# A change to a kernel

A Trainium2 kernel in Tile for eight cores. Each change is traced through the code before it is run; then its result is given, and at the end why.

## The inputs

From the reference program:

~~~python
D_MODEL = 1024
BATCH = 1
SEQ = 1024
DEPTH = 2
D_MIX = D_MODEL
N_MIXERS = 4
D_GROUP = D_MIX // N_MIXERS
MLA_HEADS = 4
MLA_Q_RANK = D_MODEL // 4
MLA_KV_RANK = D_MODEL // 8
MLA_NOPE = 64
MLA_ROPE = 32
MLA_V = D_GROUP // MLA_HEADS
ROPE_THETA = 10000.0
CONV_WIDTH = 3
CONV_CH = D_GROUP
POOL_WINDOWS = (2, 4, 8, 16)
POOL_GROUPS = len(POOL_WINDOWS)
POOL_CH = D_GROUP // POOL_GROUPS
SWA_HEADS = 4
SWA_KV_HEADS = 2
SWA_HEAD_DIM = D_GROUP // SWA_HEADS
SWA_WINDOW = 128
BLOCK = 128
D_FF = -(-8 * D_MODEL // (3 * 256)) * 256
RMS_EPS = 1e-6
IN_SPLITS = (MLA_Q_RANK, MLA_KV_RANK, MLA_ROPE,
             CONV_CH, CONV_CH, CONV_CH,
             D_GROUP,
             SWA_HEADS * SWA_HEAD_DIM,
             SWA_KV_HEADS * SWA_HEAD_DIM,
             SWA_KV_HEADS * SWA_HEAD_DIM)
D_IN = sum(IN_SPLITS)
kernel_name = "hybrid_parallel_mla_conv_pool_swa"
_drawn_inputs = setup_float32
def setup_float32(seed: int = 0) -> dict:
    key = jax.random.key(0)
    ks = jax.random.split(key, 17)
    f32 = jnp.float32
    def dense(k, shape, fan_in):
        return jax.random.normal(k, shape, f32) * fan_in ** -0.5
    def gain(k, shape):
        return 1.0 + 0.05 * jax.random.normal(k, shape, f32)
    return {
        "x": jax.random.normal(ks[0], (BATCH, SEQ, D_MODEL), f32),
        "attn_norm": gain(ks[1], (DEPTH, D_MODEL)),
        "w_in": dense(ks[2], (DEPTH, D_MODEL, D_IN), D_MODEL),
        "mla_q_norm": gain(ks[3], (DEPTH, MLA_Q_RANK)),
        "w_uq": dense(ks[4], (DEPTH, MLA_Q_RANK, MLA_HEADS * (MLA_NOPE + MLA_ROPE)), MLA_Q_RANK),
        "mla_kv_norm": gain(ks[5], (DEPTH, MLA_KV_RANK)),
        "w_ukv": dense(ks[6], (DEPTH, MLA_KV_RANK, MLA_HEADS * (MLA_NOPE + MLA_V)), MLA_KV_RANK),
        "conv_w": dense(ks[7], (DEPTH, CONV_WIDTH, CONV_CH), CONV_WIDTH),
        "pool_w": dense(ks[8], (DEPTH, POOL_GROUPS, POOL_CH, POOL_CH), POOL_CH),
        "pool_scale": gain(ks[9], (DEPTH, D_GROUP)),
        "swa_sinks": 0.5 * jax.random.normal(ks[10], (DEPTH, SWA_HEADS), f32),
        "mix_norm": gain(ks[11], (DEPTH, D_MIX)),
        "w_o": dense(ks[12], (DEPTH, D_MIX, D_MODEL), D_MIX),
        "ffn_norm": gain(ks[13], (DEPTH, D_MODEL)),
        "w_gate_up": dense(ks[14], (DEPTH, D_MODEL, 2 * D_FF), D_MODEL),
        "w_down": dense(ks[15], (DEPTH, D_FF, D_MODEL), D_FF),
        "final_norm": gain(ks[16], (D_MODEL,)),
    }
def setup_float32(seed=0):
    import zlib
    import numpy as np
    out = dict(_drawn_inputs(seed))
    spreads = {}
    factors = {'mla_q_norm': 2.682}
    for name, (base, spread) in spreads.items():
        noise = np.random.default_rng([zlib.crc32(name.encode()), seed]).standard_normal(out[name].shape)
        drawn = base * np.exp(spread * noise) if base else spread * noise
        out[name] = __import__('jax').numpy.asarray(drawn.astype(out[name].dtype))
    for name, factor in factors.items():
        out[name] = (out[name] * factor).astype(out[name].dtype)
    return out
def setup_inputs():
    return {k: jnp.asarray(v).astype(jnp.bfloat16) for k, v in setup_float32(0).items()}
~~~

## The kernel

This version passes the check below. Parts that the changes do not touch are left out, as marked.

~~~python
import math
from contextlib import ExitStack, contextmanager
import ml_dtypes
import numpy as np
import concourse.bass as bass
import concourse.replica_groups as rg
import concourse.tile as tile
from concourse import mybir
F32 = mybir.dt.float32
BF16 = mybir.dt.bfloat16
ALU = mybir.AluOpType
ACTF = mybir.ActivationFunctionType
AX = mybir.AxisListType
POOL = mybir.EngineType.Pool
ENGINES = [mybir.EngineType.PE, mybir.EngineType.DVE, mybir.EngineType.Activation, mybir.EngineType.Pool, mybir.EngineType.SP]
DEP = mybir.DependencyInfo(mybir.DependencyClass.Sync, mybir.DependencyReason.DATA)
L, S, D, DIN, DFF = 2, 1024, 1024, 1952, 2816
EPS = 1e-6
NEG = -1e30
GROUPS = [list(range(8))]
# ... lines 21 to 26 stand in the diff
    return {
        "x": (None, ("core_a", "core_b", "hbm"), None),
        "w_down": (None, "hbm", None),
    }
def _bf(a):
    return np.ascontiguousarray(np.asarray(a, dtype=np.float32).astype(ml_dtypes.bfloat16))
def _tables():
    inv = 1.0 / (10000.0 ** (np.arange(0, 32, 2, dtype=np.float32) / 32))
    ang = np.arange(S, dtype=np.float32)[:, None] * inv[None, :].astype(np.float32)
    c, s = np.cos(ang), np.sin(ang)
    tokc = np.concatenate([c, c], 1)
    toks = np.concatenate([-s, s], 1)
    tok = np.concatenate([tokc, toks], 1).astype(np.float32).reshape(8, 128, 64)
    ct = np.tile(tokc.T, (4, 1)).reshape(128, 8, 128).transpose(1, 0, 2)
    st = np.tile(toks.T, (4, 1)).reshape(128, 8, 128).transpose(1, 0, 2)
    rot = np.ascontiguousarray(np.concatenate([ct, st], 2), dtype=np.float32)
# ... lines 43 to 51 left out
    for b in range(8):
        ok = (dist >= 0) & (dist < 128) & (b * 128 + k >= 0)
        for h in range(4):
            sl = 2.0 ** (-8.0 * (h + 1) / 4)
            bias[b, :, h] = np.where(ok, -sl * dist, NEG)
    band = np.zeros((8, 128, 2, 4, 128), np.float32)
    t = np.arange(128)[None, :]
    for b in range(8):
        for half in range(2):
            src = (np.arange(128) - (128 if half == 0 else 0))[:, None]
            if half == 0 and b == 0:
                continue
            for g, w in enumerate((2, 4, 8, 16)):
                cnt = np.minimum(b * 128 + t + 1, w)
                m = np.where((src <= t) & (src > t - w), 1.0 / cnt, 0.0)
                band[b, :, half, g] = m - (src == t)
    halo = np.ones((8, 128, 1), np.float32)
    halo[0] = 0.0
    f32t = np.ascontiguousarray(np.concatenate([tok, rot, halo], 2))
    return f32t, _bf(mask), _bf(bias.reshape(8, 128, 1024)), _bf(band.reshape(8, 128, 1024)), _bf(np.eye(128))
def _route(arm, r, me=None):
    base = arm.logical - arm.logical % 8
    src = rg.logical_to_physical_core_id(arm.logical if me is None else base + me, 0)
    dst = rg.logical_to_physical_core_id(base + r, 0)
    to = rg.CoreAddress.from_physical(dst)
    return to.pnc, to.rid, rg.get_dma_mask_from_physical(src, dst)
# ... lines 78 to 81 left out
def kernel(tc: tile.TileContext, ins: dict, outs: list) -> None:
# ... lines 83 to 85 left out
    t_mask = nc.inline_tensor(mask_np, name="t_mask")
# ... lines 87 to 91 left out
    V, A, P, T, SP = nc.vector, nc.scalar, nc.gpsimd, nc.tensor, nc.sync
    w_in, w_o, wgu, wd = ins["w_in"], ins["w_o"], ins["w_gate_up"], ins["w_down"]
    with ExitStack() as es:
        const = es.enter_context(tc.tile_pool(name="const", bufs=1))
        wpool = es.enter_context(tc.tile_pool(name="wpool", bufs=1))
        fpool = es.enter_context(tc.tile_pool(name="fpool", bufs=1))
        act = es.enter_context(tc.tile_pool(name="act", bufs=1))
        act2 = es.enter_context(tc.tile_pool(name="act2", bufs=2))
        small = es.enter_context(tc.tile_pool(name="small", bufs=4))
        ps = es.enter_context(tc.tile_pool(name="ps", bufs=2, space=bass.MemoryType.PSUM))
        es.enter_context(tc.manual_schedule(engines=set(ENGINES)))
        inflight = []
        def bulk(out, in_):
# ... lines 105 to 107 left out
            inflight.append(d.ins.name)
# ... lines 109 to 114 left out
        def load_mix(l, between):
            r = w_in[l].rearrange("(k p) c -> p k c", p=128)
            b = wpool.tile([128, 8, 768], BF16, name="wb")
            c = wpool.tile([128, 8, 768], BF16, name="wc", tag="wc")
            for t, c0, src in ((b, 256, KS), (None, 0, 0), (c, 256, UC), (c, 0, GC), (c, 512, UP), (b, 0, QS), (b, 512, GB)):
                if t is None:
                    between()
                    continue
                for k in (0, 4):
                    bulk(t[:, k:k + 4, c0:c0 + 256], r[:, k:k + 4, src:src + 256])
            return b, c
        def load_wo(l):
            w = wpool.tile([128, 8, D], BF16, name="wo", tag="wc")
# ... lines 128 to 131 left out
        gus, dns = {}, {}
        def load_gu(l, c):
            fts = CHUNKS[c]
# ... lines 135 to 140 left out
            gus[c] = gu
        def load_dn(l, c):
            fts = CHUNKS[c]
            dn = fpool.tile([128, len(fts), D], BF16, name=f"dn{c}")
# ... lines 145 to 147 left out
            dns[c] = dn
        wuq, wukv = [], []
        def load_up(l):
            t = act.tile([128, 2, 384], BF16, name="wuq")
            SP.dma_start(out=t[:], in_=ins["w_uq"][l].rearrange("(k p) c -> p k c", p=128))
            wuq.append(t)
            t = const.tile([128, 512], BF16, name="wukv")
            SP.dma_start(out=t[:], in_=ins["w_ukv"][l])
            wukv.append(t)
        def load_poolw(l, eng):
            for g in range(4):
                lo = (g % 2) * 64
                eng.dma_start(out=poolz[lo:lo + 64, g // 2, lo:lo + 64], in_=ins["pool_w"][l, g])
        x_bf = act.tile([128, D], BF16, name="x_bf", tag="rec0")
        SP.dma_start(out=x_bf[:], in_=ins["x"][0, :, :])
        eye = const.tile([128, 128], BF16, name="eye")
        SP.dma_start(out=eye[:], in_=t_eye[:, :])
# ... lines 165 to 169 left out
        P.dma_start(out=tf[:], in_=t_f32[bass.ds(pid, 1), :, :].rearrange("o p f -> (o p) f"))
        tokC, tokS = tf[:, 0:32], tf[:, 32:64]
# ... lines 172 to 175 left out
        P.dma_start(out=gkv[:], in_=ins["mla_kv_norm"][:, :].partition_broadcast(128))
        P.dma_start(out=gq[:], in_=ins["mla_q_norm"][:, :].partition_broadcast(128))
# ... lines 178 to 181 left out
        P.dma_start(out=rows[0:12, :], in_=ins["conv_w"][:, :, :].rearrange("l w (t c) -> (l w t) c", c=128))
        P.dma_start(out=rows[12:16, :], in_=ins["pool_scale"][:, :].rearrange("l (t c) -> (l t) c", c=128))
        P.dma_start(out=rows[16:32, :], in_=ins["mix_norm"][:, :].rearrange("l (t c) -> (l t) c", c=128))
        maskt = const.tile([128, S], BF16, name="maskt")
        biast = const.tile([128, 4, 256], BF16, name="biast")
        band = const.tile([128, 2, 4, 128], BF16, name="band")
        wb, wc = load_mix(0, lambda: bulk(maskt[:], t_mask[bass.ds(pid, 1), :, :].rearrange("o p f -> (o p) f")))
        bulk(band[:], t_band[bass.ds(pid, 1), :, :].rearrange("o p (s g t) -> (o p) s g t", s=2, g=4))
# ... lines 190 to 194 left out
        fing = const.tile([128, D], BF16, name="fing")
        ones = const.tile([128, 128], BF16, name="ones")
        V.memset(ones[:], 1.0)
        neghalf = const.tile([128, 1], F32, name="neghalf")
        V.memset(neghalf[:], -0.5)
# ... lines 200 to 205 left out
        x = const.tile([128, D], F32, name="x")
        eyef = const.tile([128, 128], F32, name="eyef")
        wqr = const.tile([128, 2, 2, 128], BF16, name="wqr")
        cdiag = const.tile([128, 3, 2, 128], BF16, name="cdiag")
        def prep_qr(l):
            src = wuq[l][:].rearrange("p k (h e) -> p k h e", h=4)
            for k in range(2):
                d0 = wqr[:, k, 0, :].rearrange("p (h e) -> p h e", h=4)
                d1 = wqr[:, k, 1, :].rearrange("p (h e) -> p h e", h=4)
                P.tensor_copy(d0[:], src[:, k, :, 64:96])
                P.tensor_copy(d1[:, :, 0:16], src[:, k, :, 80:96])
                P.tensor_copy(d1[:, :, 16:32], src[:, k, :, 64:80])
        def prep_uk(l):
            pt = ps.tile([128, 2, 128], BF16, name="pt", tag="t")
            for h in range(4):
                b = (h % 2) * 64
                T.transpose(pt[b:b + 64, h // 2, :], wukv[l][:, h * 128:h * 128 + 64], eye[:])
            for h in range(4):
                b = (h % 2) * 64
                A.copy(wukT[b:b + 64, h, :], pt[b:b + 64, h // 2, :])
        def prep_conv(l):
            for w in range(3):
                for i in range(2):
                    c = l * 6 + w * 2 + i
                    P.tensor_scalar(cdiag[:, w, i, :], eye[:], par[:, c:c + 1], None, ALU.mult)
        def rstd_of(ssq, n):
            t = small.tile([128, 1], F32, name="rs_t")
            V.tensor_scalar(t[:], ssq, 1.0 / n, EPS, ALU.mult, ALU.add)
# ... lines 234 to 254 stand in the diff
            A.activation(h[:, 512:1024], src[:, 512:1024], ACTF.Copy, scale=r[:])
            for i in range(2):
                pt = ps.tile([128, 4, 128], BF16, name="pt", tag="t")
                for k in range(4):
                    T.transpose(pt[:, k, :], h[:, i * 512 + k * 128:i * 512 + (k + 1) * 128], eye[:])
                gc = gcol[:, g + i * 4:g + i * 4 + 4].unsqueeze(2).to_broadcast([128, 4, 128])
                V.tensor_tensor(hT[:, i * 4:i * 4 + 4, :], pt[:], gc, ALU.mult)
            return hT
        @contextmanager
        def remote(dst, ring=False):
            with tc.collective(replica_groups=GROUPS, shared_outs=[dst], sems=1, alternate_barrier_sems=ring) as cc:
                yield cc
        def send_to(cc, dst, src, to, eight=False):
            (recv,) = cc.sems
            for arm in tc.SwitchCoreId([POOL], n=128):
                pnc, rid, m = _route(arm, to(arm.logical % 8))
                cc.remote_dma(dst, src, remote_sem=recv, pid=pnc, routing_id=rid, dma_engine_mask=_eight(m) if eight else m)
            cc.wait_inc(recv, 8 if eight else 16, acquire=[dst])
        sc = 1.0 / math.sqrt(96.0)
# ... lines 274 to 281 stand in the diff
                c = 16 + l * 8 + gi * 2 + t
                return par[:, c:c + 1]
            def proj(dst, w, c0):
                for k in range(8):
# ... lines 286 to 295 stand in the diff
                for k in range(8):
                    T.matmul(pcq[:], hT[:, k, :], wa[:, k, 0:256], start=(k == 0), stop=(k == 7))
                mine = act2.tile([128, 384], BF16, name="mine")
# ... lines 299 to 310 stand in the diff
                ssq = small.tile([128, 1], F32, name="ssq")
                A.activation(junk[:], pcq[:], ACTF.Square, accum_out=ssq[:])
                ptc = ps.tile([128, 128], BF16, name="pt", tag="t")
                T.transpose(ptc[:], mine[:, 128:256], eye[:])
                ptk = ps.tile([128, 128], BF16, name="pt", tag="t")
                T.transpose(ptk[:], krn[:].rearrange("p h e -> p (h e)"), eye[:])
                V.tensor_copy(mine[:, 0:128], ptc[:])
                A.copy(mine[:, 256:384], ptk[:])
# ... lines 319 to 328 stand in the diff
                A.copy(par[:], pp[:, 0:32])
                prep_uk(0)
            cqn = act.tile([128, 256], BF16, name="cqn")
            V.scalar_tensor_tensor(cqn[:], pcq[:], rq[:], gq[:, l, :], ALU.mult, ALU.mult)
            if l == 0:
                prep_conv(0)
                P.tensor_copy(eyef[:], eye[:])
                P.tensor_copy(x[:], x_bf[:])
            mine2 = act2.tile([128, HW], BF16, name="mine2")
            st = {}
            def p_kv():
                pv = ps.tile([128, 256], F32, name="pg", tag="g")
                proj(pv[:, 0:128], wb, 256)
                for k in range(8):
                    T.matmul(pv[:, 128:256], hT[:, k, :], wb[:, k, 384:512], start=(k == 0), stop=(k == 7))
                A.copy(mine2[:, 0:256], pv[:])
            def p_two(name, w, c0):
                t = ps.tile([128, 2, 128], F32, name="pg", tag="g")
                proj(t[:, 0, :], w, c0)
                proj(t[:, 1, :], w, c0 + 128)
                st[name] = t
            ucs = act.tile([128, 2, 128], F32, name="ucs")
            zx = act2.tile([128, 2, 130], BF16, name="zx")
            def p_up():
                pup = ps.tile([128, 256], F32, name="pu", tag="g")
                for k in range(8):
                    T.matmul(pup[:], hT[:, k, :], wc[:, k, 512:768], start=(k == 0), stop=(k == 7))
                st["up"] = pup
            def z_make():
                V.tensor_tensor(zx[:, :, 2:130], st["gc"][:], ucs[:], ALU.mult)
                V.tensor_copy(mine2[:, 256:260].rearrange("p (t s) -> p t s", t=2), zx[:, :, 128:130])
            p_kv()
            pt = ps.tile([128, 2, 128], BF16, name="pt", tag="t")
            for k in range(2):
                T.transpose(pt[:, k, :], cqn[:, k * 128:(k + 1) * 128], eye[:])
            cqT = act.tile([128, 2, 128], BF16, name="cqT")
            V.tensor_copy(cqT[:], pt[:])
            if l == 1:
                p_two("uc", wc, 256)
                A.copy(ucs[:], st["uc"][:])
            pqn = ps.tile([128, 2, 128], F32, name="pt", tag="t")
            pqr = ps.tile([128, 2, 128], F32, name="pg", tag="g")
            for h in range(4):
                b = (h % 2) * 64
                for k in range(2):
                    T.matmul(pqn[b:b + 64, h // 2, :], wuq[l][:, k, h * 96:h * 96 + 64], cqT[:, k, :], start=(k == 0), stop=(k == 1))
            for m in range(2):
                for k in range(2):
                    T.matmul(pqr[:, m, :], wqr[:, k, m, :], cqT[:, k, :], start=(k == 0), stop=(k == 1))
            qn = act.tile([128, 2, 128], BF16, name="qn")
            A.copy(qn[:], pqn[:])
            q1 = act.tile([128, 128], F32, name="q1")
            q2 = act.tile([128, 128], F32, name="q2")
            V.tensor_tensor(q1[:], pqr[:, 0, :], cosT, ALU.mult)
            V.tensor_tensor(q2[:], pqr[:, 1, :], sinT, ALU.mult)
            if l == 1:
                p_two("gc", wc, 0)
            pls = [ps.tile([128, 2, 128], F32, name="pl", tag="t"), ps.tile([128, 2, 128], F32, name="pl", tag="t")]
            for h in range(4):
                T.matmul(pls[h // 2][:, h % 2, :], wukT[:, h, :], qn[:, h // 2, :], start=True, stop=True)
            for h in range(4):
                sl = slice(h * 32, (h + 1) * 32)
                V.tensor_tensor(qrz[sl, h, :], q1[sl, :], q2[sl, :], ALU.add)
            qlT = act.tile([128, 4, 128], BF16, name="qlT")
            A.copy(qlT[:, 0:2, :], pls[0][:])
            A.copy(qlT[:, 2:4, :], pls[1][:])
            if l == 1:
                z_make()
            PT = act.tile([128, 8, 4, 128], BF16, name="PT", tag="PT")
            sumA = small.tile([128, 4], F32, name="sumA")
            def scores(h):
                s = ps.tile([128, 1024], F32, name="psb", tag="s")
                for j in range(2):
                    T.matmul(s[:, j * 512:(j + 1) * 512], qlT[:, h, :], every[:, 4 * j:4 * j + 4, 0:128], start=True, stop=False)
                    T.matmul(s[:, j * 512:(j + 1) * 512], qrz[:, h, :], every[:, 4 * j:4 * j + 4, 256:384], start=False, stop=True)
                st["s", h] = s
            def smax(h):
                sm = act2.tile([128, 1024], F32, name="sm", tag="sm")
                mx = small.tile([128, 1], F32, name="mx")
                V.tensor_tensor_reduce(sm[:], st["s", h][:], maskt[:], 1.0, -3e38, ALU.add, ALU.max, mx[:])
                nm = small.tile([128, 1], F32, name="nm")
                V.tensor_scalar(nm[:], mx[:], -sc, None, ALU.mult)
                st["m", h] = sm, nm
            def sexp(h):
                sm, nm = st["m", h]
                pr = act2.tile([128, 1024], BF16, name="pr", tag="pr")
                A.activation(pr[:], sm[:], ACTF.Exp, bias=nm[:], scale=sc, accum_out=sumA[:, h:h + 1])
                st["p", h] = pr
            def ptrans(h):
                pr = st["p", h]
                pt = ps.tile([128, 8, 128], BF16, name="pt", tag="t")
                for j in range(8):
                    T.transpose(pt[:, j, :], pr[:, j * 128:(j + 1) * 128], eye[:])
                st["t", h] = pt
            def pcopy(h):
                V.tensor_copy(PT[:, :, h, :], st["t", h][:])
            def square_ch(y, gi):
                ysq = act2.tile([128, 2, 128], BF16, name="ysq")
                P.tensor_tensor(ysq[:], y[:], y[:], ALU.mult)
                st["q", gi] = y, ysq
            def ssq_ch(gi):
                y, ysq = st["q", gi]
                pss = ps.tile([128, 1], F32, name="pss", tag="t")
                for t in range(2):
                    T.matmul(pss[:], ysq[:, t, :], ones[:, 0:1], start=(t == 0), stop=(t == 1))
                r = rstd_of(pss[:], 256)
                rw = act2.tile([128, 128], F32, name="rw")
                P.tensor_scalar(rw[:], ones[:], r[:], None, ALU.mult)
                st["r", gi] = y, rw
            def scale_ch(gi):
                y, rw = st["r", gi]
                pss = ps.tile([128, 128], F32, name="pss", tag="t")
                T.matmul(pss[:], rw[:], eyef[:], start=True, stop=True)
                ys = act.tile([128, 2, 128], BF16, name=f"ys{gi}")
                for t in range(2):
                    V.scalar_tensor_tensor(ys[:, t, :], y[:, t, :], col(gi, t), pss[:], ALU.mult, ALU.mult)
                st["y", gi] = ys
            def qs_evac():
                pq2 = st["qs"]
                for h in range(4):
                    b, kb = (h % 2) * 64, (h // 2) * 64
                    A.activation(qsz[kb:kb + 64, h, :], pq2[b:b + 64, h // 2, :], ACTF.Copy, scale=0.125)
            def halo_send():
                A.copy(mine2[:, 260:516], st["up"][:])
                send_to(cc, hal[:], mine2[:], lambda r: (r + 1) % 8, eight=True)
# ... lines 454 to 459 left out
            if l == 1:
                p_up()
                wo = load_wo(1)
# ... lines 463 to 470 left out
                pcopy(0)
                p_two("qs", wb, 0)
                sexp(2)
                scores(3)
            else:
# ... lines 476 to 478 left out
                A.copy(ucs[:], st["uc"][:])
                smax(2)
                p_two("gc", wc, 0)
# ... lines 482 to 484 left out
                wo = load_wo(0)
# ... lines 486 to 490 left out
                halo_send()
                pcopy(0)
                scores(3)
            hP = act.tile([128, 8, 128], BF16, name="hP")
            live = ExitStack()
            cc = live.enter_context(remote(hP[:], ring=True))
            smax(3)
            ptrans(1)
            if l == 0:
                p_two("qs", wb, 0)
            qs_evac()
            pcopy(1)
# ... lines 503 to 509 stand in the diff
                T.matmul(sw[:], eye[:], biast[:, 2 * p:2 * p + 2, :], start=True, stop=False)
                for i in range(2):
                    h = 2 * p + i
# ... lines 513 to 525 stand in the diff
                V.tensor_reduce(m4[:, 2 * p:2 * p + 2], sws[p][:], AX.X, ALU.max)
            V.tensor_tensor(m4[:], m4[:], sinkb[:, l, :], ALU.max)
            nm4 = small.tile([128, 4], F32, name="nm4")
# ... lines 529 to 534 stand in the diff
            pm = ps.tile([128, 2, 128], F32, name="pt", tag="t")
            for t in range(2):
                T.matmul(pm[:, t, :], poolz[:, t, :], pb[:, t, :], start=True, stop=True)
            yc = act.tile([128, 2, 128], BF16, name="yc")
            for t in range(2):
                c = 12 + l * 2 + t
                A.activation(yc[:, t, :], pm[:, t, :], ACTF.Copy, scale=par[:, c:c + 1])
            square_ch(yc, 2)
            sp = act.tile([128, 4, 256], BF16, name="sp")
            sm4 = small.tile([128, 4], F32, name="sm4")
            for h in range(4):
                A.activation(sp[:, h, :], sws[h // 2][:, h % 2, :], ACTF.Exp, bias=nm4[:, h:h + 1], accum_out=sm4[:, h:h + 1])
            A.activation(es4[:], es4[:], ACTF.Exp)
            olT = act.tile([128, 4, 128], BF16, name="olT")
            pos = [ps.tile([128, 2, 128], F32, name="psb", tag="s") for _ in range(2)]
            def pv_pair(p):
# ... lines 551 to 573 stand in the diff
            for h in range(4):
                for j in range(2):
                    T.transpose(pt[:, j, h, :], sp[:, h, j * 128:(j + 1) * 128], eye[:])
            spT = act.tile([128, 2, 4, 128], BF16, name="spT")
            ya = act.tile([128, 4, 64], BF16, name="ya")
            V.tensor_tensor(ya[:], pa[:], rcA[:].unsqueeze(2).to_broadcast([128, 4, 64]), ALU.mult)
            V.tensor_copy(spT[:], pt[:])
            ssa = small.tile([128, 1], F32, name="ssa")
            A.activation(junk[:], ya[:].rearrange("p h e -> p (h e)"), ACTF.Square, accum_out=ssa[:])
            V.tensor_tensor(sm4[:], sm4[:], es4[:], ALU.add)
            V.reciprocal(sm4[:], sm4[:])
            ssq_ch(1)
            pta = ps.tile([128, 2, 128], BF16, name="pt", tag="t")
            for t in range(2):
                T.transpose(pta[:, t, :], ya[:].rearrange("p h e -> p (h e)")[:, t * 128:(t + 1) * 128], eye[:])
            yaT = act.tile([128, 2, 128], BF16, name="ys0")
            for t in range(2):
                A.activation(yaT[:, t, :], pta[:, t, :], ACTF.Copy, scale=col(0, t))
            st["y", 0] = yaT
            pd = ps.tile([128, 4, 64], F32, name="pt", tag="t")
            for h in range(4):
                b = (h // 2) * 64
                for j, vv in enumerate((hal, mine2)):
                    T.matmul(pd[:, h, :], spT[:, j, h, :], vv[:, 128 + b:192 + b], start=(j == 0), stop=(j == 1))
            yd = act.tile([128, 4, 64], BF16, name="yd")
            V.tensor_tensor(yd[:], pd[:], sm4[:].unsqueeze(2).to_broadcast([128, 4, 64]), ALU.mult)
            ssd = small.tile([128, 1], F32, name="ssd")
            A.activation(junk[:], yd[:].rearrange("p h e -> p (h e)"), ACTF.Square, accum_out=ssd[:])
            scale_ch(2)
            rd = rstd_of(ssd[:], 256)
# ... lines 604 to 618 stand in the diff
                T.transpose(ptd[:, t, :], ydn[:, t * 128:(t + 1) * 128], eye[:])
            ydT = act.tile([128, 2, 128], BF16, name="ys3")
            for t in range(2):
                A.activation(ydT[:, t, :], ptd[:, t, :], ACTF.Copy, scale=col(3, t))
# ... lines 623 to 638 stand in the diff
                load_up(1)
# ... lines 640 to 674 stand in the diff
                if l == 1:
# ... lines 676 to 685 stand in the diff
                    prep_uk(1)
                    prep_conv(1)
# ... lines 688 to 708 stand in the diff
            V.scalar_tensor_tensor(fo[:, sl], x[:, sl], r[:], fing[:, sl], ALU.mult, ALU.mult)
        for arm in tc.SwitchCoreId([POOL], n=128):
            me = arm.logical % 8
            if me == 0:
                fin.wait_entry_barrier(synchronizes=[fall[:]])
            for j in range(2):
                sl = slice(j * 512, (j + 1) * 512)
                if me == 0:
                    n = sum(bin(_route(arm, 0, me=k)[2]).count("1") for k in range(1, 8))
                    fin.wait_inc(fin.sems[j], n, acquire=[fall[:, :, sl]])
                else:
                    pnc, rid, m = _route(arm, 0)
                    fin.remote_dma(fall[:, me, sl], fo[:, sl], remote_sem=fin.sems[j], pid=pnc, routing_id=rid, dma_engine_mask=m)
        last.close()
        ov = out[0, :, :].rearrange("(r p) c -> p r c", p=128)
        SP.dma_start(out=ov[:, 0, :], in_=fo[:])
        for j in range(2):
            sl = slice(j * 512, (j + 1) * 512)
            SP.dma_start(out=ov[:, 1:5, sl], in_=fall[:, 1:5, sl])
            A.dma_start(out=ov[:, 5:8, sl], in_=fall[:, 5:8, sl])
~~~

## The check

Each version is built for the chip and then run in the instruction-level simulator with its race detector on. The run must end, and the outputs must be finite and agree with the reference within bounds. A version can fail by a data race, a semaphore race, a deadlock, NaN or inf, wrong values, a read of memory that it has not written, or a refusal by the build. The simulator fills memory that was never written with NaN and refuses most reads of bytes that still belong to an earlier tile. Tile gives a tile its slot at its first write; tiles of one tag take their slots in the order in which the code first writes them, while other ready work may be reordered; a deadlock over slots is found when the kernel is built. The race detector takes semaphore waits and drains, with what follows from them, as order. Queue order serves between TensorE's matmuls and transposes, except in the row-tile case below; on another engine it does not order a compute instruction's write after an earlier compute instruction's read, whatever the distance. It also counts as data races, when nothing orders them, two engines on one PSUM bank and 32-partition quadrant, reads included; two matmuls from different row tiles of one tiling mode into one bank and quadrant; and two Pool instructions in which different Q7 cores both read or both write the same 16 partitions, the cores being counted from each operand's start partition. A wait on an engine's compute instruction covers its earlier compute instructions. Most reads of SBUF or PSUM bytes last written under another tensor's name are refused, padding included.

## Change 1, to the kernel above

~~~diff
--- before.py
+++ after.py
@@ -21,6 +21,7 @@
 CQ, CKV, KR, GB, GC, UC, UP, QS, KS, VS = 0, 256, 384, 416, 672, 928, 1184, 1440, 1696, 1824
 FH = DFF // 2
 NFT = FH // 128
+PIECES = [(0, 512), (512, 768), (768, 1024)]
 CHUNKS = [[0, 1, 2], [3, 4, 5], [6, 7, 8], [9, 10]]
 HW = 516
 def input_shard_spec():
@@ -234,21 +235,61 @@
             r = small.tile([128, 1], F32, name="rs_r")
             P.tensor_tensor(r[:], t[:], neghalf[:], ALU.pow)
             return r
-        def square_half(src, j):
+        def square(src, lo, hi):
             junk = act.tile([128, 512], BF16, name="junk")
             ssq = small.tile([128, 1], F32, name="ssq")
-            A.activation(junk[:], src[:, j * 512:(j + 1) * 512], ACTF.Square, accum_out=ssq[:])
+            A.activation(junk[:, 0:hi - lo], src[:, lo:hi], ACTF.Square, accum_out=ssq[:])
             return ssq
-        def rms_finish(s0, s1):
-            t0 = small.tile([128, 1], F32, name="rs_a")
-            V.tensor_scalar(t0[:], s0[:], 1.0 / D, EPS, ALU.mult, ALU.add)
-            t1 = small.tile([128, 1], F32, name="rs_b")
-            V.scalar_tensor_tensor(t1[:], s1[:], 1.0 / D, t0[:], ALU.mult, ALU.add)
+        def rms_finish(ss):
+            v = small.tile([128, 1], F32, name="rs_v0")
+            V.tensor_scalar(v[:], ss[0][:], 1.0 / D, EPS, ALU.mult, ALU.add)
+            for i, q in enumerate(ss[1:]):
+                w = small.tile([128, 1], F32, name=f"rs_v{i + 1}")
+                V.scalar_tensor_tensor(w[:], q[:], 1.0 / D, v[:], ALU.mult, ALU.add)
+                v = w
             r = small.tile([128, 1], F32, name="rs_r")
-            P.tensor_tensor(r[:], t1[:], neghalf[:], ALU.pow)
-            return r
-        def norm_T(src, s0, s1, g):
-            r = rms_finish(s0, s1)
+            P.tensor_tensor(r[:], v[:], neghalf[:], ALU.pow)
+            return r, v
+        def raw_T(accs, g, ready):
+            xb = act.tile([128, D], BF16, name="h", tag="h")
+            xT = act.tile([128, 8, 128], BF16, name="hT")
+            ss, pts = [], []
+            def evac(i):
+                lo, hi = PIECES[i]
+                n = (hi - lo) // 128
+                gc = gcol[:, g + lo // 128:g + hi // 128].unsqueeze(2).to_broadcast([128, n, 128])
+                V.tensor_tensor(xT[:, lo // 128:hi // 128, :], pts[i][:, 0:n, :], gc, ALU.mult)
+            for i, (lo, hi) in enumerate(PIECES):
+                ready(i)
+                V.tensor_tensor(xb[:, lo:hi], accs[i], x[:, lo:hi], ALU.add)
+                ss.append(square(xb, lo, hi))
+                pt = ps.tile([128, 4, 128], BF16, name="pt", tag="t")
+                for k in range((hi - lo) // 128):
+                    T.transpose(pt[:, k, :], xb[:, lo + k * 128:lo + (k + 1) * 128], eye[:])
+                pts.append(pt)
+                if i == 1:
+                    evac(0)
+            evac(1)
+            evac(2)
+            return xT, ss
+        def x_add(accs):
+            for i, (lo, hi) in enumerate(PIECES):
+                V.tensor_tensor(x[:, lo:hi], accs[i], x[:, lo:hi], ALU.add)
+        def row_of(r):
+            rw = act2.tile([128, 128], F32, name="rw")
+            A.activation(rw[:], ones[:], ACTF.Copy, scale=r[:])
+            pr = ps.tile([128, 128], F32, name="prr", tag="t")
+            T.matmul(pr[:], rw[:], eyef[:], start=True, stop=True)
+            rr = act.tile([128, 128], F32, name="rr")
+            A.copy(rr[:], pr[:])
+            return rr
+        def normed(xT, rr):
+            h = act.tile([128, 8, 128], BF16, name="hTn")
+            for i in (0, 4):
+                V.tensor_tensor(h[:, i:i + 4, :], xT[:, i:i + 4, :], rr[:].unsqueeze(1).to_broadcast([128, 4, 128]), ALU.mult)
+            return h
+        def norm_T(src, ss, g):
+            r, _ = rms_finish(ss)
             h = act.tile([128, D], BF16, name="h", tag="h")
             hT = act.tile([128, 8, 128], BF16, name="hT")
             V.tensor_scalar(h[:, 0:512], src[:, 0:512], r[:], None, ALU.mult)
@@ -274,8 +315,7 @@
         gcol = const.tile([128, 32], F32, name="gcol")
         pp = ps.tile([128, 128], BF16, name="pt", tag="t")
         T.transpose(pp[:, 0:32], grow[:], eye[0:32, 0:32])
-        s0 = square_half(x_bf, 0)
-        s1 = square_half(x_bf, 1)
+        ss = [square(x_bf, 0, 512), square(x_bf, 512, 1024)]
         A.copy(gcol[:], pp[:, 0:32])
         for l in range(L):
             def col(gi, t):
@@ -286,10 +326,15 @@
                     T.matmul(dst, w[:, k, c0:c0 + 128], hT[:, k, :], start=(k == 0), stop=(k == 7))
             every = act.tile([128, 8, 384], BF16, name="every")
             with remote(every[:]) as cc:
-                hT = norm_T(x_bf if l == 0 else x, s0, s1, l * 8)
                 if l == 0:
+                    hT = norm_T(x_bf, ss, 0)
                     prep_qr(0)
-                pkv = ps.tile([128, 160], F32, name="pg", tag="g")
+                else:
+                    hT = xT
+                    rx, vx = rms_finish(ss)
+                    ev = small.tile([128, 1], F32, name="ev")
+                    V.tensor_scalar(ev[:], vx[:], EPS, None, ALU.mult)
+                pkv = ps.tile([128, 160], F32, name="pkv", tag="s")
                 for k in range(8):
                     T.matmul(pkv[:], hT[:, k, :], wa[:, k, 256:416], start=(k == 0), stop=(k == 7))
                 pcq = ps.tile([128, 256], F32, name="psb", tag="s")
@@ -299,12 +344,25 @@
                 junk = act.tile([128, 256], BF16, name="junk2")
                 ssq = small.tile([128, 1], F32, name="ssq")
                 A.activation(junk[:, 0:128], pkv[:, 0:128], ACTF.Square, accum_out=ssq[:])
-                r = rstd_of(ssq[:], 128)
+                if l == 1:
+                    rr = row_of(rx)
+                def rstd_c(q, n):
+                    if l == 0:
+                        return rstd_of(q, n)
+                    t = small.tile([128, 1], F32, name="rs_t")
+                    V.scalar_tensor_tensor(t[:], q, 1.0 / n, ev[:], ALU.mult, ALU.add)
+                    r = small.tile([128, 1], F32, name="rs_r")
+                    P.tensor_tensor(r[:], t[:], neghalf[:], ALU.pow)
+                    return r
+                r = rstd_c(ssq[:], 128)
                 k1 = small.tile([128, 32], F32, name="k1")
                 k2 = small.tile([128, 32], F32, name="k2")
-                V.tensor_tensor(k1[:], pkv[:, 128:160], tokC, ALU.mult)
-                V.tensor_tensor(k2[:, 0:16], pkv[:, 144:160], tokS[:, 0:16], ALU.mult)
-                V.tensor_tensor(k2[:, 16:32], pkv[:, 128:144], tokS[:, 16:32], ALU.mult)
+                for o, i0, tab in ((k1[:], 128, tokC), (k2[:, 0:16], 144, tokS[:, 0:16]), (k2[:, 16:32], 128, tokS[:, 16:32])):
+                    src = pkv[:, i0:i0 + tab.shape[1]]
+                    if l == 0:
+                        V.tensor_tensor(o, src, tab, ALU.mult)
+                    else:
+                        V.scalar_tensor_tensor(o, src, rx[:], tab, ALU.mult, ALU.mult)
                 V.scalar_tensor_tensor(mine[:, 128:256], pkv[:, 0:128], r[:], gkv[:, l, :], ALU.mult, ALU.mult)
                 krn = act.tile([128, 4, 32], BF16, name="krn")
                 V.tensor_tensor(krn[:], k1[:].unsqueeze(1).to_broadcast([128, 4, 32]), k2[:].unsqueeze(1).to_broadcast([128, 4, 32]), ALU.add)
@@ -319,10 +377,13 @@
                 (recv,) = cc.sems
                 inc = cc.remote_dma_broadcast_einops(every[:], mine[:], remote_sem=recv, repeat="R p f -> S p R f")
                 cc.wait_inc(recv, inc, acquire=[every[:]])
+                if l == 1:
+                    hT = normed(xT, rr)
+                    x_add(accO)
             hal = act.tile([128, HW], BF16, name=f"hal{l}")
             live = ExitStack()
             cc = live.enter_context(remote(hal[:], ring=True))
-            rq = rstd_of(ssq[:], 256)
+            rq = rstd_c(ssq[:], 256)
             if l == 0:
                 pp = ps.tile([128, 128], BF16, name="pt", tag="t")
                 T.transpose(pp[:, 0:32], rows[:], eye[0:32, 0:32])
@@ -503,7 +564,13 @@
             sexp(3)
             ptrans(2)
             V.tensor_scalar(zx[:, :, 0:2], hal[:, 256:260].rearrange("p (t s) -> p t s", t=2), halo1, None, ALU.mult)
-            pcopy(2)
+            pcp = ps.tile([128, 2, 128], F32, name="pg", tag="g")
+            for g in range(4):
+                b = (g % 2) * 64
+                for i, src in enumerate((hal, mine2)):
+                    T.matmul(pcp[b:b + 64, g // 2, :], src[:, 260 + g * 64:324 + g * 64], band[:, i, g, :], start=(i == 0), stop=(i == 1))
+            pb = act.tile([128, 2, 128], BF16, name="pb")
+            A.copy(pb[:], pcp[:])
             sws = []
             for p in range(2):
                 sw = ps.tile([128, 2, 256], F32, name="pg", tag="g")
@@ -513,13 +580,9 @@
                     T.matmul(sw[:, i, 0:128], qsz[:, h, :], hal[:, 0:128], start=False, stop=False)
                     T.matmul(sw[:, i, 128:256], qsz[:, h, :], mine2[:, 0:128], start=False, stop=(i == 1))
                 sws.append(sw)
-            pcp = ps.tile([128, 2, 128], F32, name="pt", tag="t")
-            for g in range(4):
-                b = (g % 2) * 64
-                for i, src in enumerate((hal, mine2)):
-                    T.matmul(pcp[b:b + 64, g // 2, :], src[:, 260 + g * 64:324 + g * 64], band[:, i, g, :], start=(i == 0), stop=(i == 1))
-            pb = act.tile([128, 2, 128], BF16, name="pb")
-            A.copy(pb[:], pcp[:])
+            pgb = ps.tile([128, 2, 128], F32, name="psb", tag="s")
+            proj(pgb[:, 0, :], wb, 512)
+            proj(pgb[:, 1, :], wb, 640)
             ptrans(3)
             m4 = small.tile([128, 4], F32, name="m4")
             for p in range(2):
@@ -529,6 +592,9 @@
             V.tensor_scalar(nm4[:], m4[:], -1.0, None, ALU.mult)
             es4 = small.tile([128, 4], F32, name="es4")
             V.tensor_tensor(es4[:], nm4[:], sinkb[:, l, :], ALU.add)
+            pcopy(2)
+            gbt = act.tile([128, 2, 128], F32, name="gbt")
+            V.tensor_copy(gbt[:], pgb[:])
             pcopy(3)
             rcA = small.tile([128, 4], F32, name="rcA")
             V.reciprocal(rcA[:], sumA[:])
@@ -551,23 +617,18 @@
                 for j in range(8):
                     T.matmul(pos[p][:], every[:, j, 128:256], PT[:, j, 2 * p:2 * p + 2, :], start=(j == 0), stop=(j == 7))
             pv_pair(0)
-            pgb = ps.tile([128, 2, 128], F32, name="pt", tag="t")
-            proj(pgb[:, 0, :], wb, 512)
-            proj(pgb[:, 1, :], wb, 640)
-            gbt = act.tile([128, 2, 128], F32, name="gbt")
-            V.tensor_copy(gbt[:], pgb[:])
             pv_pair(1)
             pcc = ps.tile([128, 2, 128], F32, name="pt", tag="t")
             for t in range(2):
                 for w in range(3):
                     T.matmul(pcc[:, t, :], cdiag[:, w, t, :], zx[:, t, w:w + 128], start=(w == 0), stop=(w == 2))
             V.tensor_copy(olT[:, 0:2, :], pos[0][:])
-            V.tensor_copy(olT[:, 2:4, :], pos[1][:])
+            A.copy(olT[:, 2:4, :], pos[1][:])
             yb = act.tile([128, 2, 128], BF16, name="yb")
             V.tensor_tensor(yb[:], pcc[:], gbt[:], ALU.mult)
             square_ch(yb, 1)
             ssq_ch(2)
-            pa = ps.tile([128, 4, 64], F32, name="pt", tag="t")
+            pa = ps.tile([128, 4, 64], F32, name="psb", tag="s")
             for h in range(4):
                 T.matmul(pa[:, h, :], olT[:, h, :], wukv[l][:, h * 128 + 64:h * 128 + 128], start=True, stop=True)
             pt = ps.tile([128, 2, 4, 128], BF16, name="pt", tag="t")
@@ -604,15 +665,18 @@
             ra = rstd_of(ssa[:], 256)
             ydn = act.tile([128, 256], BF16, name="ydn")
             V.tensor_scalar(ydn[:], yd[:].rearrange("p h e -> p (h e)"), rd[:], None, ALU.mult)
-            acca = [ps.tile([128, 512], F32, name="psb", tag="s") for _ in range(2)]
+            acca = ps.tile([128, 1024], F32, name="psb", tag="s")
             accs = [ps.tile([128, 512], F32, name="acc", tag="g") for _ in range(2)]
-            def out_proj(ac, gi, first, last):
-                for j in range(2):
-                    sl = slice(j * 512, (j + 1) * 512)
+            accs.append(ps.tile([128, 512], F32, name="psb", tag="s"))
+            accs = [a[:, 0:hi - lo] for a, (lo, hi) in zip(accs, PIECES)]
+            def out_proj(gi, first=False, last=False):
+                for a, (lo, hi) in zip(accs, PIECES):
                     for t in range(2):
-                        T.matmul(ac[j][:], st["y", gi][:, t, :], wo[:, 2 * gi + t, sl], start=(first and t == 0), stop=(last and t == 1))
-            out_proj(acca, 0, True, True)
-            out_proj(accs, 2, True, False)
+                        T.matmul(a, st["y", gi][:, t, :], wo[:, 2 * gi + t, lo:hi], start=(first and t == 0), stop=(last and t == 1))
+            for j in range(2):
+                for t in range(2):
+                    T.matmul(acca[:, j * 512:(j + 1) * 512], yaT[:, t, :], wo[:, t, j * 512:(j + 1) * 512], start=(t == 0), stop=(t == 1))
+            out_proj(2, first=True)
             scale_ch(1)
             ptd = ps.tile([128, 2, 128], BF16, name="pt", tag="t")
             for t in range(2):
@@ -623,16 +687,47 @@
             st["y", 3] = ydT
             for j in range(2):
                 sl = slice(j * 512, (j + 1) * 512)
-                V.scalar_tensor_tensor(x[:, sl], acca[j][:], ra[:], x[:, sl], ALU.mult, ALU.add)
-            out_proj(accs, 1, False, False)
-            out_proj(accs, 3, False, True)
-            ss = []
-            for j in range(2):
-                sl = slice(j * 512, (j + 1) * 512)
-                V.tensor_tensor(x[:, sl], accs[j][:], x[:, sl], ALU.add)
-                ss.append(square_half(x, j))
-            hT = norm_T(x, ss[0], ss[1], 16 + l * 8)
-            send_to(cc, hP[:], hT[:], lambda r: r ^ 1)
+                V.scalar_tensor_tensor(x[:, sl], acca[:, sl], ra[:], x[:, sl], ALU.mult, ALU.add)
+            out_proj(1)
+            def out_proj_3(i):
+                lo, hi = PIECES[i]
+                for t in range(2):
+                    T.matmul(accs[i], ydT[:, t, :], wo[:, 6 + t, lo:hi], start=False, stop=(t == 1))
+            xT, ss = raw_T(accs, 16 + l * 8, lambda i: out_proj_3(i))
+            x_add(accs)
+            rx, _ = rms_finish(ss)
+            fgu, fdn = dict(gus), dict(dns)
+            aa = act.tile([128, 2, NFT, 128], BF16, name="aa", tag="PT")
+            aT = [aa[:, s] for s in range(2)]
+            def gate_up(c, s, mid=None):
+                n = len(CHUNKS[c])
+                src = xT if s == 0 else hP
+                pg = ps.tile([128, 3, 128], F32, name="pg", tag="g")
+                pu = ps.tile([128, 3, 128], F32, name="pu", tag="t")
+                for u, dst in ((0, pg), (1, pu)):
+                    for i in range(n):
+                        for k in range(8):
+                            T.matmul(dst[:, i, :], fgu[c][:, k, u, i * 128:(i + 1) * 128], src[:, k, :], start=(k == 0), stop=(k == 7))
+                    if u == 0 and mid is not None:
+                        mid()
+                g, u = pg, pu
+                if s == 0:
+                    rb = st["rr"][:].unsqueeze(1).to_broadcast([128, n, 128])
+                    g = act2.tile([128, 3, 128], F32, name="gs", tag="sm")
+                    V.tensor_tensor(g[:, 0:n], pg[:, 0:n], rb, ALU.mult)
+                    u = act2.tile([128, 3, 128], F32, name="us", tag="sm")
+                th = act2.tile([128, 3, 128], F32, name="th", tag="pr")
+                A.activation(th[:, 0:n], g[:, 0:n], ACTF.Tanh, scale=0.5)
+                if s == 0:
+                    V.tensor_tensor(u[:, 0:n], pu[:, 0:n], rb, ALU.mult)
+                V.scalar_tensor_tensor(th[:, 0:n], th[:, 0:n], 1.0, g[:, 0:n], ALU.add, ALU.mult)
+                f0 = CHUNKS[c][0]
+                V.scalar_tensor_tensor(aT[s][:, f0:f0 + n, :], th[:, 0:n], 0.5, u[:, 0:n], ALU.mult, ALU.mult)
+            def send_h():
+                st["rr"] = row_of(rx)
+                hn = normed(xT, st["rr"])
+                send_to(cc, hP[:], hn[:], lambda r: r ^ 1)
+            gate_up(0, 0, send_h)
             live.close()
             if l == 0:
                 wa = load_wa(1)
@@ -640,35 +735,18 @@
                 wb, wc = load_mix(1, lambda: None)
                 load_poolw(1, SP)
                 SP.dma_start(out=fing[:], in_=ins["final_norm"][:].partition_broadcast(128))
-            fgu, fdn = dict(gus), dict(dns)
-            if l == 0:
                 for c in (0, 1):
                     load_gu(1, c)
                     load_dn(1, c)
-            aa = act.tile([128, 2, NFT, 128], BF16, name="aa", tag="PT")
-            aT = [aa[:, s] for s in range(2)]
-            def gate_up(c, s):
-                n = len(CHUNKS[c])
-                src = hT if s == 0 else hP
-                pg = ps.tile([128, 3, 128], F32, name="pg", tag="g")
-                pu = ps.tile([128, 3, 128], F32, name="pu", tag="t")
-                for u, dst in ((0, pg), (1, pu)):
-                    for i in range(n):
-                        for k in range(8):
-                            T.matmul(dst[:, i, :], fgu[c][:, k, u, i * 128:(i + 1) * 128], src[:, k, :], start=(k == 0), stop=(k == 7))
-                th = act2.tile([128, 3, 128], F32, name="th", tag="pr")
-                A.activation(th[:, 0:n], pg[:, 0:n], ACTF.Tanh, scale=0.5)
-                V.scalar_tensor_tensor(th[:, 0:n], th[:, 0:n], 1.0, pg[:, 0:n], ALU.add, ALU.mult)
-                f0 = CHUNKS[c][0]
-                V.scalar_tensor_tensor(aT[s][:, f0:f0 + n, :], th[:, 0:n], 0.5, pu[:, 0:n], ALU.mult, ALU.mult)
-            def down(accs, s, cs, js=(0, 1)):
-                for j in js:
-                    for c in cs:
-                        for i, ft in enumerate(CHUNKS[c]):
-                            T.matmul(accs[j][:], aT[s][:, ft, :], fdn[c][:, i, j * 512:(j + 1) * 512], start=(ft == 0), stop=(ft == NFT - 1))
+            def down(acc, s, cs, lo, hi):
+                for c in cs:
+                    for i, ft in enumerate(CHUNKS[c]):
+                        T.matmul(acc, aT[s][:, ft, :], fdn[c][:, i, lo:hi], start=(ft == 0), stop=(ft == NFT - 1))
+            def down_p(cs):
+                for j in range(2):
+                    down(accP[j][:], 1, cs, j * 512, (j + 1) * 512)
             rec = act.tile([128, D], BF16, name="rec")
             with remote(rec[:], ring=True) as cc:
-                gate_up(0, 0)
                 gate_up(1, 0)
                 gate_up(0, 1)
                 gate_up(1, 1)
@@ -676,10 +754,10 @@
                     fall = wpool.tile([128, 8, D], BF16, name="fall", tag="wc")
                     P.memset(fall[:, 1:8, :], 0.0)
                 accP = [ps.tile([128, 512], F32, name="psb", tag="s") for _ in range(2)]
-                down(accP, 1, [0])
+                down_p([0])
                 gate_up(2, 0)
                 gate_up(2, 1)
-                down(accP, 1, [1])
+                down_p([1])
                 gate_up(3, 0)
                 if l == 0:
                     prep_qr(1)
@@ -688,21 +766,27 @@
                 gate_up(3, 1)
                 snd = act.tile([128, D], BF16, name="snd", tag="h")
                 for j in range(2):
-                    down(accP, 1, [2, 3], (j,))
+                    down(accP[j][:], 1, [2, 3], j * 512, (j + 1) * 512)
                     (A.copy if j == 0 else V.tensor_copy)(snd[:, j * 512:(j + 1) * 512], accP[j][:])
                 send_to(cc, rec[:], snd[:], lambda r: r ^ 1)
             if l == L - 1:
                 last = ExitStack()
                 fin = last.enter_context(tc.collective(replica_groups=GROUPS, shared_outs=[fall[:]], sems=2, alternate_barrier_sems=True))
-            accO = [ps.tile([128, 512], F32, name="acc", tag="g") for _ in range(2)]
+            accO = [ps.tile([128, 512], F32, name="psb", tag="s")] + [ps.tile([128, 512], F32, name="acc", tag="g") for _ in range(2)]
+            accO = [a[:, 0:hi - lo] for a, (lo, hi) in zip(accO, PIECES)]
             V.tensor_tensor(x[:], x[:], rec[:], ALU.add)
+            def down_o(i):
+                lo, hi = PIECES[i]
+                down(accO[i], 0, [0, 1, 2, 3], lo, hi)
+            if l == 0:
+                xT, ss = raw_T(accO, 8, down_o)
+                continue
             ss = []
-            for j in range(2):
-                down(accO, 0, [0, 1, 2, 3], (j,))
-                V.tensor_tensor(x[:, j * 512:(j + 1) * 512], accO[j][:], x[:, j * 512:(j + 1) * 512], ALU.add)
-                ss.append(square_half(x, j))
-            s0, s1 = ss
-        r = rms_finish(s0, s1)
+            for i, (lo, hi) in enumerate(PIECES):
+                down_o(i)
+                V.tensor_tensor(x[:, lo:hi], accO[i], x[:, lo:hi], ALU.add)
+                ss.append(square(x, lo, hi))
+        r, _ = rms_finish(ss)
         fo = act.tile([128, D], BF16, name="fo", tag="h")
         for j in range(2):
             sl = slice(j * 512, (j + 1) * 512)
~~~

### Trace

1. Hunks in order.
 - `PIECES`: three column ranges 512, 256, 256.
 - `square`, `rms_finish`, `raw_T`, `x_add`, `row_of`, `normed`: new or rewritten helpers. They use SBUF tags `h`, `hT`, `hTn`, `rw`, `rr`, and PSUM tag `t` for `pt` and `prr`.
 - Layer head: `pkv` moves from PSUM tag `g` to `s`; layer 1 uses raw `xT` with `rx`, `ev`, `rstd_c`.
 - After `cc.wait_inc`: layer 1 runs `normed`, then `x_add(accO)`.
 - Mixer: `pcp` moves from `t` to `g` and earlier; `pgb` and `pa` move from `t` to `s`; `pcopy(2)` moves later; one `olT` copy goes to ScalarE.
 - Output projection: `acca` becomes one two-bank `s` tile; `accs` are two `g` tiles and one `s` tile.
 - FFN: `gate_up` takes raw `xT` and scales by `rr`; `send_h` runs as `mid`.
 - Tail: `accO` is one `s` tile and two `g` tiles; layer 0 ends with `raw_T(accO, 8, down_o)` and `continue`.

2. PSUM space. `s` holds at most 1024 fp32, which is 4 KiB or two banks, times two slots. `t` and `g` have 2 KiB tiles, two slots each. That is 4 + 2 + 2 = 8 banks, the count the Trainium skill's PSUM page gives. Space closes; each tag has two slots.

3. Algebra of the raw path. For layer 1, `xT` carries x times gain without rstd. With v = mean(x²) + eps, the latent's true variance is ssq/(n·v) + eps, so its rstd times v^-0.5 equals (ssq/n + eps·v)^-0.5. `ev` is `vx` times `EPS` and `rstd_c` adds it to q/n: equal. `k1`, `k2` receive `rx` as scalar. In `gate_up`, both `pg` and `pu` are multiplied by `rb` for s == 0, while `hP` carries the normed partner tile. Values agree.

4. `raw_T` on tag `t`: three `pt` tiles, two slots. Piece 0 takes one slot, piece 1 the other; `evac(0)` is issued at i == 1, so piece 2's first transpose finds a slot freed by an already issued VectorE read. This closes.

5. Mixer slots in `t`: `ptrans(3)` needs the slot of `ptrans(1)`, and `pcopy(1)` stands earlier. After it, `pcopy(2)` and `pcopy(3)` come before the next `t` user. In `g`: `pcp` follows the `qs` tile and earlier ones already evacuated; `sws[0]` reuses `qs`'s slot after `qs_evac`; `sws[1]` needs `pcp` released, and `A.copy(pb[:], pcp[:])` is issued before. This closes.

6. Mixer slots in `s`, in first-write order: scores 0 to 3, `pgb`, `pos[0]`, `pos[1]`, `pa`, `acca`, `accs[2]`. `pgb` needs scores(2) read: `smax(2)` is printed before for layer 0; layer 1's call lies in left-out lines. `pos[0]` needs `smax(3)`, printed before. `pos[1]` needs `V.tensor_copy(gbt[:], pgb[:])`, before. `pa` needs the VectorE `olT` copy, `acca` the ScalarE one, `accs[2]` the `ya` multiply. All issued earlier.

7. `g` in the FFN: `accs[0]` and `accs[1]` stay live until `x_add(accs)`, which stands right after `raw_T` and before `gate_up(0, 0, send_h)` writes `pg`. `prr` inside `mid` takes a `t` slot; `pu` is first written after. `gs` and `us` take two `sm` slots. Closed.

8. SBUF reuse. `rr` and `hTn` have one slot each; layer 0's `rr` is last read by `gate_up(3, 0)` and `hn` by the exchange, both before layer 1's `row_of` and `normed`. `xb` on tag `h` follows `snd`, whose exchange is inside the preceding `with`. No stale name read appears.

9. The layer boundary in `s`. First writes in order: `accP[0]`, `accP[1]` by `down_p([0])`; `accO[0]` by `down_o(0)`; then layer 1's `pkv` and `pcq`, both tag `s`. With slots a and b: `accP[0]` in a, `accP[1]` in b. `accO[0]` takes a after the `snd` copy of j == 0. `pkv` takes b after the copy of j == 1. `pcq` therefore needs a, i.e. the release of `accO[0]`. Where is the last reader of `accO[0]`?

10. Readers of `accO[0]`: `V.tensor_tensor(xb[:, lo:hi], accs[i], x[:, lo:hi], ALU.add)` in `raw_T`, and `x_add(accO)`. For layer 0 the `continue` leaves the second read to layer 1, where it is printed after `cc.wait_inc(recv, inc, acquire=[every[:]])` and after `hT = normed(xT, rr)`. So the release of slot a follows that VectorE add. Three tiles, `accO[0]`, `pkv`, `pcq`, contend for two slots. The move of `pkv` to `s` avoided the two `accO` tiles in `g`, but put it beside `pcq`.

11. Can the add be reached before `pcq` is written? TensorE's stream is `pkv` matmuls, `pcq` matmuls, the `prr` matmul of `row_of(rx)`, transpose `ptc`, transpose `ptk`. VectorE's stream before `x_add` holds `V.tensor_copy(mine[:, 0:128], ptc[:])` and the two multiplies of `normed`, which need `rr`. `ptc` and `prr` both stand behind the `pcq` matmuls on TensorE; the Trainium skill's TensorE page says matmuls start and complete in program order, only weight loads being pulled ahead. Hence: `pcq` matmul needs `x_add` of piece 0; that add stands on VectorE behind a copy of `ptc`; `ptc` stands on TensorE behind `pcq`. A cycle of three.

12. Does something break the cycle? `pkv`'s release does not help: the last reader is `V.scalar_tensor_tensor(mine[:, 128:256], ...)`, which does precede the `ptc` copy, but slot b is freed only if that runs before `pcq` is allocated. Could `pcq` take slot b then? Checking the readers of `pkv`: ScalarE `Square`, printed after the `pcq` matmuls; three `k` operations; the `mine` write, which needs `r = rstd_c(...)` on VectorE and GpSimd. Those depend on `pkv`, `rx` and `ev`, apart from the `row_of` issued between.

13. Correction to the hope in step 12: `row_of(rx)` puts `A.activation(rw...)` and then `A.copy(rr[:], pr[:])` on ScalarE, after the `Square` of `pkv`. VectorE's chain for `mine` does not read `rr`. So on the printed order, `pkv`'s readers could all finish while `pcq` waits, and slot b could then fall free for `pcq`. Whether the slot is taken by whichever release comes first, or by rotation, decides: a free-pool allocator could hand b to `pcq`, a rotating one hands it a. Tile's allocator draws from a free pool with release waits.

14. Testing the free-pool case. Scheduling with all engines under `manual_schedule`, TensorE is blocked at `pcq`; VectorE and ScalarE proceed through `pkv`'s readers and the work among them: `Square`, `rw`, then `A.copy(rr)` blocked on `prr`; VectorE `rstd_c`, `k1`, `k2`, `mine`, `krn`. Releasing `pkv` needs only those readers done. Then `pcq` enters b, TensorE continues, and the cycle dissolves at the price of a stall. That also matches the next users: layer 1's first `scores` tile needs one freed slot, and `x_add` frees a by then.

15. Weighing. The riskiest new access is the `pcq` write with `accO[0]` still held. It closes if slot b passes on through `V.scalar_tensor_tensor(mine[:, 128:256], pkv[:, 0:128], ...)`, which depends on nothing behind `pcq`; it hangs if the slot is bound to `accO[0]`. No other hunk yields a fault. The free-pool reading favours a version that builds and gives right values, with a slot deadlock as the main remaining danger.

Verdict before the run: it passes the check (chance of passing: 62 in 100).

### Result

The version passed the check.

## Why change 1 passed

A near version deadlocked:

~~~text
concourse.bass_interp.DeadlockException: Deadlock detected!
Tile pr_1834 (needed by I-1835, InstMatmult from kernel.py::282) is waiting for a slot of tag 's' of pool 'ps' (bufs=2); all of that tag's slots are held by psb_1732, psb_1819.
Tile wo_2004 (needed by I-2005, InstDMACopy from kernel.py::106) is waiting for a slot of tag 'wc' of pool 'wpool' (bufs=1); all of that tag's slots are held by wc_1157.
If the tiles on a line above must be live at the same time, raise bufs= for their tag or give some of them another tag.
Core 0, ins I-1837, InstTensorCopy from kernel.py::284 deadlocked waiting for instruction I-1835, InstMatmult from kernel.py::282 to complete in instruction I-1837
[cut]
~~~

From that version to this one:

~~~diff
--- before.py
+++ after.py
@@ -279,5 +279,5 @@
             rw = act2.tile([128, 128], F32, name="rw")
             A.activation(rw[:], ones[:], ACTF.Copy, scale=r[:])
-            pr = ps.tile([128, 128], F32, name="pr", tag="s")
+            pr = ps.tile([128, 128], F32, name="prr", tag="t")
             T.matmul(pr[:], rw[:], eyef[:], start=True, stop=True)
             rr = act.tile([128, 128], F32, name="rr")
~~~

The tightest place is layer 1's head. On tag `s`, two slots, `accO[0]` stays held until `x_add(accO)`, printed after `hT = normed(xT, rr)`, which needs `rr`. So whatever `row_of(rx)` allocates must not need that slot. It does not: `ps.tile([128, 128], F32, name="prr", tag="t")`. The `t` slots hold `raw_T`'s `pt` tiles, whose reads `evac(1)` and `evac(2)` are VectorE work issued earlier and independent of `rr`.

The near version differs only in this tile's name, which has no part in the fault, and in giving it tag `s`. Its message says `pr_1834` waits while `psb_1732` and `psb_1819` hold both slots; by name and order these are likely `accO[0]` and `pcq`. `accO[0]` waits for `x_add`, hence for `rr`. `pcq` waits for its Square, printed on ScalarE behind `A.copy(rr[:], pr[:])`, the copy the message likely reports as I-1837 stuck on I-1835; its last reader, the `cqn` multiply, is printed later still, after `x_add(accO)`. So `rr` waits on itself. The `wo` line is likely a consequence.

`pkv` is not among the holders: it was released, and `pcq` got a slot beside `accO[0]`. Its readers need nothing behind `pcq`. The rule, that a tile waits until some tile of its tag is released, is stated by the message; the cycle comes from the code.

On a chip. No chip run of this version is shown, and a pass in the simulator leaves that open.

The trace in hindsight. The forecast was right; step 14 decided it: `pkv`'s readers finish without `pcq`, so its slot passes on.

False: step 9, "`pcq` therefore needs a": it can take `pkv`'s slot. Step 11, "`pcq` matmul needs `x_add` of piece 0" and the "cycle of three": neither holds. Step 12, "`pkv`'s release does not help": it does; steps 13 and 14 withdraw these.

Step 15 calls the `pcq` write the riskiest. The near run breaks at the next tile, `row_of`'s, whose tag at layer 1's head no step tests; step 7 covers it only inside `mid`. Step 6 rests on left-out lines for layer 1's `smax(2)`. Step 13's free-pool reading, on which step 14 rests, was unproven; the near version's holder list and the pass settle it.

To carry over. When a change keeps a PSUM accumulator live across a new chain, check that no tile allocated inside that chain shares the accumulator's tag unless another slot of the tag is freed by work that does not wait on the chain.
